# A change to a kernel

A Trainium2 kernel in raw Bass. Each change is traced through the code before it is run; then its result is given, and at the end why.

## The inputs

From the reference program:

~~~python
D_MODEL = 1024
BATCH = 1
SEQ = 256
DEPTH = 1
N_MIXERS = 4
CHUNK = 64
CONV_K = 5
PLE_DIM = 256
GDN_QK_HEADS = 8
GDN_V_HEADS = 16
GDN_HEAD_DIM = 128
GDN_KEY_WIDTH = GDN_QK_HEADS * GDN_HEAD_DIM
GDN_VAL_WIDTH = GDN_V_HEADS * GDN_HEAD_DIM
GDN_CONV_CH = 2 * GDN_KEY_WIDTH + GDN_VAL_WIDTH
GDN_IN = GDN_CONV_CH + GDN_VAL_WIDTH + 4 * GDN_V_HEADS
M2_D_INNER = 2 * D_MODEL
M2_HEAD_DIM = 64
M2_HEADS = M2_D_INNER // M2_HEAD_DIM
M2_GROUPS = 4
M2_HEADS_PER_GROUP = M2_HEADS // M2_GROUPS
M2_STATE = 128
M2_CONV_CH = M2_D_INNER + 2 * M2_GROUPS * M2_STATE
M2_IN = M2_D_INNER + M2_CONV_CH + 2 * M2_HEADS
HG_EXPAND = 128
HG_HEADS = D_MODEL // HG_EXPAND
HG_WIDTH = HG_HEADS * HG_EXPAND
HG_IN = 5 * HG_WIDTH
GLA_HEADS = 4
GLA_KEY_WIDTH = D_MODEL // 2
GLA_VAL_WIDTH = D_MODEL
GLA_K = GLA_KEY_WIDTH // GLA_HEADS
GLA_V = GLA_VAL_WIDTH // GLA_HEADS
GLA_GATE_RANK = 16
GLA_GATE_TEMP = 16.0
GLA_IN = 2 * GLA_KEY_WIDTH + 2 * GLA_VAL_WIDTH + 2 * GLA_GATE_RANK
def setup_inputs(seed=0):
    out = dict(first_inputs(seed))
    for name, value in second_inputs(seed + 1).items():
        if name != "x":
            out[name + "_2"] = value
    return out
def setup_inputs(seed=0):
    import zlib
    import numpy as np
    out = dict(_drawn_inputs(seed))
    spreads = {}
    factors = {'gdn_norm_w': 2.805,
     'moe_b_group': 8.0,
     'moe_b_router': 4.663,
     'e_norm_2': 2.729,
     'e_g_head_2': 4.725,
     'e_s_pool_2': 5.519,
     'o_norm_2': 3.845,
     'o_g_kv_2': 8.0,
     'o_g_q_2': 8.0,
     'o_g_k_2': 8.0}
    for name, (base, spread) in spreads.items():
        noise = np.random.default_rng([zlib.crc32(name.encode()), seed]).standard_normal(out[name].shape)
        drawn = base * np.exp(spread * noise) if base else spread * noise
        out[name] = jnp.asarray(drawn.astype(out[name].dtype))
    for name, factor in factors.items():
        out[name] = (out[name] * factor).astype(out[name].dtype)
    return out
~~~

## The kernel

This version passes the check below. Parts that the changes do not touch are left out, as marked.

~~~python
import numpy as np
import concourse.bass as bass
from concourse import mybir
F32 = mybir.dt.float32
ALU = mybir.AluOpType
ACT = mybir.ActivationFunctionType
AX, AXY = mybir.AxisListType.X, mybir.AxisListType.XY
P = 128
T = 256
NT = T // P
D = 1024
KT = D // P
UC = 256
QKH, VH, HD = 8, 16, 128
REP = VH // QKH
TAPS = 5
# ... lines 17 to 20 left out
CH, CD = 16, 64
IH, IDIM = 4, 64
CAP = 32
GRP = 4
STEPS = EXPERTS // GRP
OUT_SLOTS = ((3, 4, 5, 0), (1, 2, 3, 4))
OUT_BANKS = (0, 1, 3, 4)
RING = (6, 7, 8, 9, 10, 11, 12, 13, 14, 15, 16, 17, 5, 0, 1, 2, 3, 4)
SEL = 64
BUCKETS, MAXDIST = 32, 128
ALPHA = 2.0 ** 0.25
BIG = 1e30
LEVELS = (1, 2, 4, 8, 16, 32)
NSLOT = 18
# ... lines 35 to 50 left out
class Signal:
    def __init__(self, sem, base, step):
        self.sem, self.base, self.step, self.n = sem, base, step, 0
    def up(self):
        self.n += self.step
        return self.sem, self.step
# ... lines 57 to 59 left out
    def last(self):
        assert self.base + self.n > 0
        return self.sem, self.base + self.n
class Signals:
    def __init__(self, nc):
        self.nc, self.idle, self.lent = nc, {}, []
    def of(self, engine, name, step=1):
# ... lines 67 to 71 left out
    def stage_done(self):
        for key, signal in self.lent:
            self.idle[key].append((signal.sem, signal.base + signal.n))
# ... lines 75 to 77 left out
def constants():
# ... lines 79 to 81 left out
    half = P // 2
# ... lines 83 to 125 left out
class Build:
    def __init__(self, nc, ins, out):
        self.nc, self.ins, self.out = nc, ins, out
        self.signals = Signals(nc)
        self.multiplied = [Signal(nc.alloc_semaphore(f"slot{s}_multiplied"), 0, 1) for s in range(NSLOT)]
        self.arrived = [Signal(nc.alloc_semaphore(f"slot{s}_arrived"), 0, 16) for s in range(NSLOT)]
        self.stored = Signal(nc.alloc_semaphore("output_stored"), 0, 16)
        self.ps = nc.alloc_psum_tensor("ps", [P, 8, 512], F32)
        self.slots = nc.alloc_sbuf_tensor("slots", [P, 6, KT, UC], F32)
        self.warm = nc.alloc_sbuf_tensor("warm", [P, 8], F32)
        self.spill = nc.alloc_sbuf_tensor("spill", [P, 1], mybir.dt.int32)
        self.bias_rows = nc.dram_tensor("bias_rows", (CH, 2 * T), F32, kind="Internal").ap()
        self.x = nc.alloc_sbuf_tensor("x", [P, NT, D], F32)
        self.xt = nc.alloc_sbuf_tensor("xt", [P, KT, T], F32)
        self.yt = nc.alloc_sbuf_tensor("yt", [P, 16, T], F32)
# ... lines 141 to 160 left out
    def bank(self, b, n=512, at=0):
        return self.ps[:, b, at:at + n]
# ... lines 163 to 178 left out
    def fill(self, slot, unit):
        SP, filled = self.nc.sync, self.arrived[slot].n // 16
        if filled:
            SP.wait_ge(*self.multiplied[slot](filled))
        SP.dma_start(self.slot(slot), self.ins["wu"][unit]).then_inc(*self.arrived[slot].up())
    def project(self, lhs, units, halves, emptied=None, slots=(0, 1, 2, 3)):
        M, groups, done = self.nc.tensor, 4 // halves, []
        for i in range(units // halves):
            cg = i % groups
            if i >= groups:
                M.wait_ge(*emptied(i - groups + 1))
            for h in range(halves):
                s = slots[(i * halves + h) % len(slots)]
                M.wait_ge(*self.arrived[s](self.multiplied[s].n + 1))
# ... lines 193 to 197 left out
                q.then_inc(*self.multiplied[s].up())
            done.append(self.multiplied[s].last())
        return done
    def turn_tensor(self, src, ktiles, banks, turned, kept):
        M = self.nc.tensor
        n = len(banks)
        for j in range(ktiles // 2):
            if j >= n:
                M.wait_ge(*kept(j - n + 1))
            for k in range(2):
                for t in range(NT):
                    q = M.transpose(self.bank(banks[j % n], P, (2 * k + t) * P),
                                    src[:, t, (2 * j + k) * P:(2 * j + k + 1) * P], self.c["ident"])
            q.then_inc(*turned.up())
    def turn_scalar(self, dst, ktiles, banks, turned, kept, scale=None):
        A, n = self.nc.scalar, len(banks)
# ... lines 214 to 222 left out
    def gdn(self):
        al, g, new = self.alloc, Place(), self.signals.of
        H2, M8 = P // 2, [P, 2, 4, P // 2]
        g.wab, g.alog, g.dtb = al("wab", [P, KT, 64]), al("alog", [P, 32]), al("dtb", [P, 32])
        g.cw, g.nw = al("cw", [P, QKH, 4 * TAPS]), al("gdn_nw", [P, 1])
# ... lines 228 to 238 left out
        g.D, g.dm, g.at, g.mt, g.X, g.Y = (al(n, M8) for n in ("D", "dm", "at", "mt", "X", "Y"))
        g.att = [al(f"att{b}", M8) for b in range(2)]
# ... lines 241 to 247 stand in the diff
        g.lvt = self.c["levels"].rearrange("p (l n) -> p l n", l=len(LEVELS))
        g.halves = (slice(0, H2), slice(H2, P))
        g.step = ((0, 0), (1, 0), (1, 1), (0, 1))
        g.inputs, g.xt_in, g.common, g.constants, self.x_in = (
            new("SP", n, 16) for n in ("gate_inputs_in", "xt_in", "common_in", "delta_constants_in", "x_in"))
        (g.gates, g.sums, g.rows, g.q_done, g.v0_done, g.z0_done, g.unit_sums, g.v_turned, g.keys, g.o_turned, g.x0,
         g.ys, g.zx, g.zw, g.reads, g.us, g.avs, g.adds) = (
            new("PE", n) for n in ("gates", "gate_sums", "decay_rows", "q_projected", "v0_projected", "z0_projected",
# ... lines 256 to 258 left out
        (g.gate_exps, g.gate_ln, g.gate_kept, g.qk_kept, g.vr_kept, g.qk_silu, g.v_silu, g.z_silu, g.norm_ln, g.norms, g.z_kept,
         g.v_kept, g.k_kept, g.decays, g.x_kept, g.y_kept, g.u_kept, g.u2_kept, g.out_squares, g.out_ln,
         g.out_norms, self.y_made) = (
            new("ACT", n) for n in ("gate_exps", "gate_ln", "gate_kept", "qk_kept", "v_raw_kept", "qk_silu", "v_silu", "z_silu",
                                    "norm_ln", "norms", "z_kept", "v_kept", "k_kept", "decays", "x_kept", "y_kept",
                                    "u_kept", "u_scaled", "out_squares", "out_ln", "out_norms", "y_made"))
        (g.cleared, g.gate_s1, g.gate_abs, g.gate_g, g.gate_done, g.tap_qk, g.tap_v, g.qk_conv, g.v_conv, g.squared, g.unit, g.barred,
         g.a_made, g.w_step, g.w_made, g.attn_made, g.x_made, g.s_kept, g.r_made, g.oq_made, g.o_made, g.o_scaled) = (
            new("DVE", n) for n in ("raw_cleared", "gate_s1", "gate_abs", "gate_g", "gates_done", "qk_taps", "v_taps", "qk_convolved", "v_convolved",
# ... lines 268 to 273 stand in the diff
        self.gdn_tensor(g)
        self.gdn_scalar(g)
        self.gdn_vector(g)
        self.gdn_gpsimd(g)
    def gdn_sync(self, g):
        SP, I = self.nc.sync, self.ins
# ... lines 280 to 299 left out
        for h in range(QKH):
            self.fill(1, U_GDN + 3 * h + 4 if h + 1 < QKH else U_GOUT + 1)
            self.fill(2, U_GDN + 3 * h + 5 if h + 1 < QKH else U_GOUT + 3)
            if h + 3 < QKH + 1:
# ... lines 304 to 308 left out
    def gdn_tensor(self, g):
        M, c, bank, ps = self.nc.tensor, self.c, self.bank, self.ps
# ... lines 311 to 313 left out
        chunk = lambda x, cc: slice(cc * P + x * 64, cc * P + x * 64 + 64)
        tile = lambda cc: slice(cc * P, (cc + 1) * P)
        def project_half(h, j, part):
            s, n = j // 2, j % 2
            if part == 0:
                M.wait_ge(*self.arrived[s](h + 1))
# ... lines 320 to 325 left out
                if j in (2, 3):
                    M.wait_ge(*(g.qk_kept(2 * (h + 1) + n + 1) if h + 1 < QKH else g.z_kept(2 * (h - 1) + n + 1)))
                if j > 3:
                    M.wait_ge(*g.vr_kept(2 * h + n + 1))
            for k in range(4 * part, 4 * part + 4):
                if j < 4:
                    q = M.matmul(bank(n, T), self.slots[:, s, k, n * P:(n + 1) * P], self.xt[:, k, :],
                                 start=(k == 0), stop=(k == KT - 1))
                else:
                    q = M.matmul(bank(n, UC), g.xp[:, k, tile(n)], self.slots[:, s, k, :],
                                 start=(k == 0), stop=(k == KT - 1))
            if part == 1:
# ... lines 338 to 347 stand in the diff
            M.wait_ge(*g.masked(5 * h + l))
            if l == 1:
# ... lines 350 to 383 left out
        def solve(h, n):
            cc, w = g.step[n]
            if n == 0:
                M.wait_ge(*g.x_made(9 * h + 9))
                M.wait_ge(*g.v_kept(h + 1))
# ... lines 389 to 393 left out
            for v in range(REP):
# ... lines 395 to 399 left out
        def attend(h, n):
# ... lines 401 to 403 left out
            for v in range(REP):
# ... lines 405 to 408 left out
        def add_state(h, n):
# ... lines 410 to 412 left out
            elif h > 0:
# ... lines 414 to 417 left out
        def unit_sums(h):
            M.wait_ge(*g.squared(h + 1))
            M.wait_ge(*g.barred(h + 1))
            M.matmul(bank(2), c["ones"], g.sq[:, :, :].rearrange("p z t -> p (z t)"), start=True, stop=True).then_inc(
# ... lines 422 to 428 stand in the diff
            q.then_inc(*g.v_turned.up())
        def keys(h):
# ... lines 431 to 439 left out
                    q = M.matmul(ps[hx[x], 3, 256 + cc * P:256 + (cc + 1) * P], cv[:, 1, chunk(x, cc)], kq, start=True,
                                 stop=True, skip_group_check=True)
# ... lines 442 to 449 stand in the diff
            q.then_inc(*g.o_turned.up())
# ... lines 451 to 460 left out
        for cc in range(2):
# ... lines 462 to 465 left out
        for j in range(2):
            for part in range(2):
                project_half(0, j, part)
# ... lines 469 to 482 left out
        decay_rows(0)
        for j in range(2):
            for part in range(2):
                project_half(1, j, part)
        unit_sums(0)
        keys(0)
        first_x(0)
# ... lines 490 to 506 stand in the diff
            if level:
# ... lines 508 to 528 stand in the diff
            if ahead:
                unit_sums(h + 1)
            if level:
# ... lines 532 to 553 stand in the diff
            if level:
# ... lines 555 to 564 stand in the diff
                level_z(h, 5)
# ... lines 566 to 578 stand in the diff
                project_half(h + 2, 1, 0)
            if ahead:
                first_x(h + 1)
            if level:
                turn_v(h)
            if h + 2 < QKH:
# ... lines 585 to 604 stand in the diff
        def decay(h, cc):
            A.wait_ge(*g.barred(h + 1))
# ... lines 607 to 612 left out
        def keep_qk(h, j):
            A.wait_ge(*(g.q_done(h + 1) if j == 0 else self.multiplied[0](h + 1)))
# ... lines 615 to 617 left out
        def keep_vr(h, j):
            A.wait_ge(*(g.v0_done(h + 1) if j == 0 else self.multiplied[1](h + 1)))
# ... lines 620 to 627 left out
        def keep_u(h, n):
# ... lines 629 to 631 left out
            if n < 3:
                if h == 0 and n == 0:
                    A.wait_ge(*g.cleared2(1))
                for x in range(2):
                    for v in range(REP):
# ... lines 637 to 639 left out
        def silu(h):
            A.wait_ge(*g.qk_conv(2 * h + 2))
            A.activation(g.cn[:, 0:2], g.cn[:, 0:2], ACT.Silu).then_inc(*g.qk_silu.up())
        def silu_v(h):
# ... lines 644 to 646 left out
            for cc in range(2):
                q = A.activation(g.vv[:, :, cc * P:(cc + 1) * P].rearrange("p v (x i) -> p v x i", x=2),
                                 self.chunks(g.cn[:, 2:4], cc), ACT.Silu)
# ... lines 650 to 666 stand in the diff
                A.wait_ge(*g.z_silu(h))
            A.activation(g.zr[:, cc], two(cc, UC), ACT.Copy).then_inc(*g.z_kept.up())
        def keep_v(h):
            A.wait_ge(*g.v_turned(h + 1))
            A.activation(g.vtm[h % 2][:, :, :, :].rearrange("p c v e -> p (c v e)"), bank(2), ACT.Copy).then_inc(
                *g.v_kept.up())
# ... lines 673 to 689 stand in the diff
            A.wait_ge(*g.o_turned(h + 1))
            src = bank(2).rearrange("p (c v x i) -> p c v x i", c=2, v=REP, x=2)
            y = self.yt[:, 2 * h:2 * h + 2, :]
            for cc in range(2):
                A.activation(self.chunks(y, cc), src[:, cc], ACT.Copy, scale=g.nw[:, 0:1]).then_inc(
                    *self.y_made.up())
# ... lines 696 to 723 left out
        for h in range(QKH + 1):
            level, step, ahead = h < QKH, h > 0, h + 1 < QKH
            if level:
# ... lines 727 to 732 stand in the diff
            if ahead:
                silu(h + 1)
# ... lines 735 to 738 left out
                keep_vr(h, 1)
                keep_y(h, 3)
# ... lines 741 to 746 stand in the diff
            if step:
                keep_u(h - 1, 2)
            if ahead:
                decay(h + 1, 1)
            if level:
# ... lines 752 to 757 stand in the diff
                keep_u(h - 1, 3)
            if ahead:
                keep_x(h + 1)
                keep_k(h + 1)
            if level:
# ... lines 763 to 771 stand in the diff
        by_cc = lambda a: a.rearrange("p a b i -> p a (b i)")
        eights = lambda a: a.rearrange("p a b i -> p (a b) i")
        wide = lambda n: self.c[n].unsqueeze(1).to_broadcast([P, 2, 256])
        def bars(h):
            V.wait_ge(*g.rows(h + 1))
            if h > 0:
                V.wait_ge(*g.attn_made(h))
            V.tensor_tensor(by_cc(g.dm), bank(2).rearrange("p (a n) -> p a n", a=2), wide("bars"),
                            ALU.subtract).then_inc(*g.barred.up())
        def conv(h, pair, tap):
# ... lines 782 to 786 left out
            for s in (2 * pair, 2 * pair + 1):
                src, w = g.raw[:, s, tap:tap + T], g.cw[:, h, s * TAPS + tap:s * TAPS + tap + 1]
                if tap == 0:
                    V.tensor_scalar(g.cn[:, s], src, w, None, ALU.mult).then_inc(*g.taps[pair].up())
                else:
                    V.wait_ge(*g.taps[pair](8 * h + 2 * (tap - 1) + s % 2 + 1))
                    q = V.scalar_tensor_tensor(g.cn[:, s], src, w, g.cn[:, s], ALU.mult, ALU.add)
# ... lines 794 to 840 left out
        def left(h, n):
            cc, w = g.step[n]
            V.wait_ge(*g.reads(3 * h + n))
            for v in range(REP):
                q = V.scalar_tensor_tensor(g.R[:, v, :], ps[:, 6, v * P:(v + 1) * P],
                                           g.neg[:, cc, w, 2 * h + v:2 * h + v + 1], g.vtm[h % 2][:, cc, v, :],
                                           ALU.mult, ALU.add)
            q.then_inc(*g.r_made.up())
            if n == 2:
# ... lines 850 to 863 stand in the diff
            V.wait_ge(*g.adds(3 * h + n + 1))
            if n == 0:
# ... lines 866 to 868 left out
            else:
                V.wait_ge(*g.s_kept(3 * h + n))
                for x in range(2):
                    for v in range(REP):
                        s = g.S[:, w ^ x, v, :]
                        q = V.scalar_tensor_tensor(s, s, g.eg[:, x, cc, w ^ x, 2 * h + v:2 * h + v + 1],
                                                   ps[:, 6, (2 * x + v) * P:(2 * x + v + 1) * P], ALU.mult, ALU.add)
            q.then_inc(*g.s_kept.up())
# ... lines 877 to 886 stand in the diff
                V.tensor_tensor(o, o, src, ALU.add).then_inc(*g.o_made.up())
        def out_scale(h):
            V.wait_ge(*g.out_norms(h + 1))
            V.wait_ge(*g.z_silu(h + 1))
            if h > 0:
# ... lines 892 to 899 stand in the diff
        V.wait_ge(*g.inputs(5))
        ab = bank(2, 128).rearrange("p (c z) -> p c z", c=2)
        V.tensor_tensor(g.s1[:, :, 0:32], ab[:, :, 0:32], g.dtb[:, :].unsqueeze(1).to_broadcast([P, 2, 32]), ALU.add)
# ... lines 903 to 907 left out
        V.scalar_tensor_tensor(g.s1[:, :, 0:32], g.s1[:, :, 0:32], 0.0, g.s2[:, :, 0:32], ALU.max, ALU.add)
# ... lines 909 to 920 left out
        V.tensor_tensor(pair(g.ss), bank(4, 64), pair(g.lb), ALU.add).then_inc(*g.gate_g.up())
# ... lines 922 to 928 left out
        bars(0)
        squares(0)
        apply_unit(0)
        triangles(0)
        attention(0)
# ... lines 934 to 942 stand in the diff
                conv(h + 1, 0, 2)
            if step:
                state(h - 1, 0)
                out(h - 1, 0)
            if ahead:
# ... lines 948 to 950 left out
            if ahead:
# ... lines 952 to 954 left out
            if ahead:
# ... lines 956 to 963 left out
            if step:
# ... lines 965 to 970 stand in the diff
                conv(h, 1, 3)
# ... lines 972 to 980 left out
            if ahead:
                triangles(h + 1)
            if step:
# ... lines 984 to 991 stand in the diff
        def spread(h):
# ... lines 993 to 1012 left out
        for h in range(QKH):
            for l in range(1, 6):
                mask(h, l)
                if l == 1 and h + 2 < QKH:
                    spread(h + 2)
    def moe(self):
        al, g, new = self.alloc, Place(), self.signals.of
# ... lines 1020 to 1041 left out
        g.half = lambda b: self.bank(b).rearrange("p (k s) -> p k s", k=KT // 2)
# ... lines 1043 to 1055 left out
        g.spill_in, g.spill_hidden, g.spill_turned, g.spill_downed, g.spill_over, g.spill_silu, g.spill_kept, \
            g.spill_made, g.spill_share = (
                Signal(self.nc.alloc_semaphore(n), 0, step) for n, step in (
# ... lines 1059 to 1079 left out
    def moe_sync(self, g):
        SP, I = self.nc.sync, self.ins
        SP.wait_ge(*self.y_made(2 * QKH))
# ... lines 1083 to 1088 left out
        SP.wait_ge(*self.multiplied[4](2))
# ... lines 1090 to 1096 left out
        for s in range(6):
            self.fill(s, U_PE + s)
# ... lines 1099 to 1110 stand in the diff
        M.wait_ge(*g.loaded(4))
        for t in range(NT):
# ... lines 1113 to 1140 left out
        def arrived(i, j):
            slots = [RING[(12 * i + 4 * j + e) % NSLOT] for e in range(GRP)]
            for s in slots:
                M.wait_ge(*self.arrived[s](self.multiplied[s].n + 1))
# ... lines 1145 to 1147 left out
        for i in range(STEPS):
            for half in range(2):
                slots = arrived(i, half)
# ... lines 1151 to 1155 left out
                for k in range(KT // 2):
                    for e in range(GRP):
# ... lines 1158 to 1161 left out
                        if k == KT // 2 - 1:
                            q.then_inc(*self.multiplied[slots[e]].up())
# ... lines 1164 to 1179 left out
            slots = arrived(i, 2)
# ... lines 1181 to 1184 left out
            for b in range(2):
                for f in range(FT):
                    for e in range(GRP):
# ... lines 1188 to 1191 left out
                        if b == 1 and f == FT - 1:
                            q.then_inc(*self.multiplied[slots[e]].up())
# ... lines 1194 to 1197 left out
    def moe_scalar(self, g):
        A = self.nc.scalar
# ... lines 1200 to 1207 left out
        A.activation(g.xg[:, 0:4], g.half(0), ACT.Copy).then_inc(*g.xg_a.up())
        for i in range(STEPS):
# ... lines 1210 to 1212 left out
            A.activation(g.sg[:, :], self.bank(2, HID), ACT.Silu).then_inc(*g.silu.up())
# ... lines 1214 to 1216 left out
            if i + 1 < STEPS:
                A.wait_ge(*g.gathered_a(i + 2))
                A.activation(g.xg[:, 0:4], g.half(0), ACT.Copy).then_inc(*g.xg_a.up())
# ... lines 1220 to 1228 left out
        A, var = self.nc.scalar, stats[:, :, 13:14]
        A.wait_ge(*ready)
        A.activation(var, var, ACT.Ln, bias=self.col(1)).then_inc(*g.var_ln.up())
        A.wait_ge(*g.var_ln(n + 1))
        A.activation(var, var, ACT.Exp, scale=-0.5).then_inc(*g.var_exp.up())
    def norm_vector(self, g, row, var):
        V, st = self.nc.vector, g.stats
# ... lines 1236 to 1239 left out
        V.wait_ge(*g.step.last())
# ... lines 1241 to 1249 left out
        V.wait_ge(*g.step.last())
        V.wait_ge(*g.var_exp(row + 1))
        for t in range(NT):
            x = self.x[:, t]
            q = V.scalar_tensor_tensor(x, x, st[:, t, 13:14], g.rows[:, 1], ALU.mult, ALU.add)
        q.then_inc(*g.normed.up())
    def moe_vector(self, g):
        V, c, bank, m = self.nc.vector, self.c, self.bank, g.m
        NG = GROUPS + EXPERTS
        def v(q):
            q.then_inc(*g.step.up())
            V.wait_ge(*g.step.last())
        def first_of(o, x, mx, rank, n):
            v(V.tensor_tensor(o, x, mx.to_broadcast([P, NT, n]), ALU.is_equal))
            v(V.tensor_tensor(o, o, rank, ALU.mult))
# ... lines 1265 to 1276 stand in the diff
        r8 = c["rank8"].rearrange("p (t n) -> p t n", t=NT)
        lg, g1, e1, e2, o1, o2 = g.lg, g.g1, g.e1, g.e2, g.o1, g.o2
# ... lines 1279 to 1281 left out
        v(V.tensor_tensor(lg[:, :, :], bank(2, NT * NG).rearrange("p (t n) -> p t n", t=NT),
                          g.br[:, :].unsqueeze(1).to_broadcast([P, NT, NG]), ALU.add))
# ... lines 1284 to 1288 left out
        v(V.tensor_reduce(m[:, :, 1], e1[:, :, 0:GROUPS], AX, ALU.add))
# ... lines 1290 to 1293 left out
        for a, b in ((0, 1), (2, 3), (0, 2)):
            v(V.tensor_tensor(comb[:, :, a], comb[:, :, a], comb[:, :, b], ALU.add))
# ... lines 1296 to 1298 left out
        v(V.scalar_tensor_tensor(e2[:, :, :], o1[:, :, :], -BIG, e1[:, :, :], ALU.mult, ALU.add))
# ... lines 1300 to 1303 left out
        v(V.tensor_scalar(m[:, :, 5], m[:, :, 4], 1.0, None, ALU.add))
# ... lines 1305 to 1335 left out
        V.tensor_copy(g.xg[:, 4:8], g.half(1)).then_inc(*g.xg_v.up())
        for i in range(STEPS):
# ... lines 1338 to 1349 left out
            if i + 1 < STEPS:
                V.wait_ge(*g.gathered(i + 2))
                V.tensor_copy(g.xg[:, 4:8], g.half(1)).then_inc(*g.xg_v.up())
# ... lines 1353 to 1366 left out
        M, FT, bank = self.nc.tensor, HID // P, self.bank
# ... lines 1368 to 1390 left out
        A, FT = self.nc.scalar, HID // P
# ... lines 1392 to 1402 left out
        V = self.nc.vector
# ... lines 1404 to 1413 left out
    def moe_end_vector(self, g):
        V = self.nc.vector
# ... lines 1416 to 1421 left out
        V.wait_ge(*g.step.last())
        self.norm_vector(g, 1, g.var2)
        self.norm_scalar(g, g.stats, g.var2(1), 1)
    def embed(self):
        al, g, new = self.alloc, Place(), self.signals.of
# ... lines 1427 to 1432 left out
        SP, A, V = self.nc.sync, self.nc.scalar, self.nc.vector
# ... lines 1434 to 1443 left out
    def embed_tensor(self, g):
        M = self.nc.tensor
# ... lines 1446 to 1449 left out
        M.wait_ge(*self.arrived[4](self.multiplied[4].n + 1))
        wp = self.slots[:, 4].rearrange("p a b -> p (a b)").rearrange("p (f n) -> p f n", f=2)
        for cg in range(4):
# ... lines 1453 to 1457 left out
        q.then_inc(*self.multiplied[4].up())
        g.embedded = self.multiplied[4].last()
        g.projected = self.project(self.xt, 4, 1)
    def embed_scalar(self, g):
        A = self.nc.scalar
        A.activation(self.warm[:, 2:3], self.col(3), ACT.Ln)
        self.turn_scalar(self.xt, KT, [0, 1], g.turned, g.xt_kept)
        for cg in range(4):
            A.wait_ge(*g.projected[cg])
            A.activation(g.sg[:, cg], self.bank(cg).rearrange("p (t n) -> p t n", t=NT), ACT.Sigmoid).then_inc(
                *g.gates.up())
    def embed_vector(self, g):
        V = self.nc.vector
        for cg in range(4):
            V.wait_ge(*g.embedded)
            V.wait_ge(*g.gates(cg + 1))
            V.tensor_tensor(g.sg[:, cg], g.sg[:, cg], self.bank(4 + cg).rearrange("p (t n) -> p t n", t=NT),
                            ALU.mult).then_inc(*g.gated.up())
            V.wait_ge(*g.gated(cg + 1))
            xc = self.x[:, :, cg * UC:(cg + 1) * UC]
            V.tensor_tensor(xc, xc, g.sg[:, cg], ALU.add).then_inc(*self.embedded.up())
    def even(self):
        al, g, new = self.alloc, Place(), self.signals.of
# ... lines 1481 to 1518 left out
    def even_sync(self, g):
        SP, I = self.nc.sync, self.ins
        SP.wait_ge(*self.embedded(4))
        n = const_map("pool")[1]
        SP.wait_ge(*self.multiplied[4](self.arrived[4].n // 16))
        SP.dma_start(self.slots[:, 4].rearrange("p a b -> p (a b)")[:, 0:n], I["c_pool"]).then_inc(
# ... lines 1525 to 1538 left out
    def norm_rows_scalar(self, g, src, sq, width, eps):
        A, st = self.nc.scalar, g.st
# ... lines 1541 to 1543 left out
        A.wait_ge(*g.st_sq.last())
        A.activation(st[:, 0:NT], st[:, 0:NT], ACT.Ln, scale=1.0 / width, bias=self.col(eps)).then_inc(*g.st_ln.up())
        A.wait_ge(*g.st_ln.last())
        A.activation(st[:, 0:NT], st[:, 0:NT], ACT.Exp, scale=-0.5).then_inc(*g.st_exp.up())
    def even_tensor(self, g):
        M, c, bank = self.nc.tensor, self.c, self.bank
# ... lines 1550 to 1559 left out
        for i in range(2):
            for s in range(4):
                if i > 0:
                    M.wait_ge(*g.raw_kept(s + 1))
                M.wait_ge(*self.arrived[s](self.multiplied[s].n + 1))
# ... lines 1565 to 1568 left out
                q.then_inc(*self.multiplied[s].up())
# ... lines 1570 to 1577 left out
        g.projected = self.project(self.xt, 4, 1)
# ... lines 1579 to 1612 left out
        M.wait_ge(*self.arrived[4](self.multiplied[4].n + 1))
        M.wait_ge(*self.arrived[5](self.multiplied[5].n + 1))
        win = c["window"].rearrange("p (g s t) -> p g s t", g=4, s=NT)
        pw = self.slots[:, 5].rearrange("p a b -> p (a b)").rearrange("p (g f n) -> p g f n", g=4, f=2)
        for i in range(4):
# ... lines 1618 to 1622 left out
            q.then_inc(*(self.multiplied[4] if i == 3 else g.pooled).up())
# ... lines 1624 to 1630 left out
            q.then_inc(*(self.multiplied[5] if i == 3 else g.mixed).up())
# ... lines 1632 to 1638 left out
        g.out_done = self.project(self.yt, 8, 2, self.even_added)
    def project_on(self, g, n):
        M, done = self.nc.tensor, []
        for s in range(4):
            M.wait_ge(*g.kept(n + s - 3))
            M.wait_ge(*self.arrived[s](self.multiplied[s].n + 1))
# ... lines 1645 to 1649 left out
            q.then_inc(*self.multiplied[s].up())
            done.append(self.multiplied[s].last())
        return done
    def even_scalar(self, g):
        A, bank = self.nc.scalar, self.bank
# ... lines 1655 to 1664 left out
        for i in range(2):
# ... lines 1666 to 1673 left out
            A.activation(o, o, ACT.Silu).then_inc(*g.silu.up())
        for cg in range(4):
            A.wait_ge(*g.projected[cg])
# ... lines 1677 to 1688 left out
        for n in range(4, 20):
            A.wait_ge(*g.projected[n])
# ... lines 1691 to 1693 left out
            A.activation(dst, bank(i % 4).rearrange("p (t n) -> p t n", t=NT),
                         ACT.Silu if i < 8 else ACT.Copy).then_inc(*g.kept.up())
# ... lines 1696 to 1721 left out
    def even_vector(self, g):
        V, c, bank = self.nc.vector, self.c, self.bank
        def v(q):
            q.then_inc(*g.step.up())
            V.wait_ge(*g.step.last())
# ... lines 1727 to 1740 left out
        for i in range(2):
# ... lines 1742 to 1744 left out
            for s in range(4):
                V.wait_ge(*g.raw_kept(4 * i + s + 1))
                for tap in range(4):
                    for n in range(2):
                        j = 2 * s + n
                        o, src = g.qk[:, 8 * i + j, :], g.raw[:, j, tap:tap + T]
                        if tap == 0:
                            V.tensor_scalar(o, src, g.cws[:, j, 0:1], None, ALU.mult).then_inc(*g.tap.up())
                        else:
                            V.wait_ge(*g.tap(24 * i + 6 * s + 2 * (tap - 1) + n + 1))
                            V.scalar_tensor_tensor(o, src, g.cws[:, j, tap:tap + 1], o, ALU.mult, ALU.add).then_inc(
# ... lines 1756 to 1763 left out
        for t in range(NT):
# ... lines 1765 to 1773 left out
            for h in range(AH):
                src = bank(4 + h // 2, T, (h % 2) * T) if t == 1 else bank(6, P, h * P)
                q = V.scalar_tensor_tensor(w[:, h], src, AD ** -0.5, w[:, h], ALU.mult, ALU.mult,
                                           accum_out=mm[:, 2, t, h:h + 1])
# ... lines 1778 to 1790 left out
        for i in range(4):
            V.wait_ge(*(g.mix_done if i == 3 else g.mixed(i + 1)))
            cols = g.pj[:, 2, :, i * UC:(i + 1) * UC]
            V.tensor_tensor(cols, cols, bank(2 + i % 2).rearrange("p (t n) -> p t n", t=NT), ALU.mult).then_inc(
# ... lines 1795 to 1802 left out
        for i in range(4):
            V.wait_ge(*g.out_done[i])
            cols = self.x[:, :, i * UC:(i + 1) * UC]
            V.tensor_tensor(cols, cols, bank(i % 2).rearrange("p (t n) -> p t n", t=NT), ALU.add).then_inc(
                *self.even_added.up())
    def odd(self):
        al, g, new = self.alloc, Place(), self.signals.of
# ... lines 1810 to 1841 left out
        (g.xn_made, g.step, g.masked, g.squares, g.scaled, g.biased, g.maxed, g.out_made, g.added) = (
            new("DVE", n) for n in ("xn_made", "vector_step", "mask_made", "squares_made", "qk_scaled",
                                    "logits_biased", "maxima_made", "out_made", "odd_added"))
# ... lines 1845 to 1854 left out
    def odd_sync(self, g):
        SP, I = self.nc.sync, self.ins
# ... lines 1857 to 1864 left out
        for t in range(NT):
            src = bass.AP(self.bias_rows.tensor, P, [[1, P], [2 * T, CH], [1, (t + 1) * P]])
            SP.dma_start(g.tb[t][:, :, :], src).then_inc(*g.bias_in.up())
# ... lines 1868 to 1872 left out
    def odd_tensor(self, g):
        M, c, bank = self.nc.tensor, self.c, self.bank
# ... lines 1875 to 1880 left out
        M.wait_ge(*self.arrived[4](self.multiplied[4].n + 1))
        M.wait_ge(*self.arrived[5](self.multiplied[5].n + 1))
# ... lines 1883 to 1886 left out
        q.then_inc(*self.multiplied[5].up())
# ... lines 1888 to 1899 left out
        q.then_inc(*self.multiplied[4].up())
# ... lines 1901 to 1911 left out
        g.projected = self.project(self.xt, 8, 1, g.kept)
# ... lines 1913 to 1926 left out
        M.wait_ge(*self.arrived[4](self.multiplied[4].n + 1))
        expand(4)
        M.wait_ge(*self.arrived[5](self.multiplied[5].n + 1))
# ... lines 1930 to 1977 left out
        g.out_done = self.project(self.xt, 4, 1)
    def odd_scalar(self, g):
        A, bank = self.nc.scalar, self.bank
# ... lines 1981 to 2008 left out
        A.activation(g.s4[:, 0:NT], g.s4[:, 0:NT], ACT.Ln, scale=1.0 / UC, bias=self.col(0)).then_inc(*g.c_ln.up())
# ... lines 2010 to 2016 left out
        for i in range(8):
            A.wait_ge(*g.projected[i])
# ... lines 2019 to 2022 left out
        A.activation(g.pq[:, 1], g.pq[:, 1], ACT.Silu).then_inc(*g.z_silu.up())
# ... lines 2024 to 2058 left out
    def odd_vector(self, g):
        V, c, bank = self.nc.vector, self.c, self.bank
        def v(q):
            q.then_inc(*g.step.up())
            V.wait_ge(*g.step.last())
# ... lines 2064 to 2088 left out
        V.wait_ge(*g.projected[7])
        for n, src in ((0, g.pq[:, 0]), (1, g.kk)):
# ... lines 2091 to 2093 left out
            V.tensor_reduce(g.sh[:, n], tv, AX, ALU.add).then_inc(*g.squares.up())
            V.wait_ge(*g.squares(n + 1))
        V.wait_ge(*g.s_exp(1))
        for n, src in ((0, g.pq[:, 0]), (1, g.kk)):
# ... lines 2098 to 2102 left out
        for n in range(4 * NT + 1):
# ... lines 2104 to 2118 left out
            if n in (4, 8):
# ... lines 2120 to 2122 left out
                V.wait_ge(*g.z_silu(1))
# ... lines 2124 to 2128 left out
        for i in range(4):
            V.wait_ge(*g.out_done[i])
            cols = self.x[:, :, i * UC:(i + 1) * UC]
            V.tensor_tensor(cols, cols, self.two(i), ALU.add).then_inc(*g.added.up())
    def odd_gpsimd(self, g):
        G = self.nc.gpsimd
        G.wait_ge(*g.bias_in(2))
        for t in range(NT):
            S = (t + 1) * P
            G.wait_ge(*g.masked(2 * t + 2))
            for i in range(4):
                o = g.tb[t][:, 4 * i:4 * i + 4, :]
                G.tensor_tensor(o, o, g.mask[:, t, 0:S][:, ::-1].unsqueeze(1).to_broadcast([P, 4, S]),
                                ALU.add).then_inc(*g.bias_masked.up())
# ... lines 2143 to 2145 left out
def layout(I):
    A = {}
# ... lines 2148 to 2155 left out
        heads.append(np.stack([pack_units(q)[0, 0] for q in parts]))
    cols = lambda w: pack_units(w)[0]
# ... lines 2158 to 2200 left out
    I = {k: np.asarray(v) for k, v in inputs.items()}
    A = layout(I)
    for k in KEEP:
        A[k] = I[k]
# ... lines 2205 to 2214 left out
    A = arrays_of(inputs)
# ... lines 2216 to 2220 left out
~~~

## The check

Each version is built for the chip and then run in the instruction-level simulator with its race detector on. The run must end, and the outputs must be finite and agree with the reference within bounds. A version can fail by a data race, a semaphore race, a deadlock, NaN or inf, wrong values, a read of memory that it has not written, or a refusal by the build. The simulator fills memory that was never written with NaN and refuses most reads of bytes that still belong to an earlier tile. The race detector takes semaphore waits and drains, with what follows from them, as order. Queue order serves between TensorE's matmuls and transposes, except in the row-tile case below; on another engine it does not order a compute instruction's write after an earlier compute instruction's read, whatever the distance. It also counts as data races, when nothing orders them, two engines on one PSUM bank and 32-partition quadrant, reads included; two matmuls from different row tiles of one tiling mode into one bank and quadrant; and two Pool instructions in which different Q7 cores both read or both write the same 16 partitions, the cores being counted from each operand's start partition. A wait on an engine's compute instruction covers its earlier compute instructions. Most reads of SBUF or PSUM bytes last written under another tensor's name are refused, padding included.

## Change 1, to the kernel above

~~~diff
--- before.py
+++ after.py
@@ -241,7 +241,8 @@
         g.W = [al(f"W{b}", M8) for b in range(3)]
         g.ktm = [al(f"ktm{b}", [P, 2, P]) for b in range(2)]
         g.vtm = [al(f"vtm{b}", [P, 2, REP, P]) for b in range(2)]
-        g.zr, g.zs, g.o, g.os = (al(n, [P, 2, REP, P]) for n in ("zr", "zs", "o", "os"))
+        g.zr, g.os = (al(n, [P, 2, REP, P]) for n in ("zr", "os"))
+        g.o, g.zs = ([al(f"{n}{b}", [P, 2, REP, P]) for b in range(2)] for n in ("o", "zs"))
         g.S, g.U2 = al("S", [P, 2, REP, P]), al("U2", [P, 2, REP, P])
         g.R, g.U = al("R", [P, REP, P]), al("U", [P, REP, P])
         g.ost, g.junk = al("ost", [P, 4]), al("junk", [P, P])
@@ -268,6 +269,7 @@
                                     "squared", "unit_keys", "decay_barred", "a_made", "w_step", "w_made",
                                     "attn_made", "x_made", "state_kept", "rows_left", "queries_out", "out_summed",
                                     "out_scaled"))
+        self.out_done = new("PE", "out_projected")
         g.taps = (g.tap_qk, g.tap_v)
         g.cleared2, g.spread, g.masked = (new("POOL", n) for n in ("u2_cleared", "gates_spread", "level_masked"))
         self.gdn_sync(g)
@@ -338,10 +340,8 @@
                 q.then_inc(*(self.multiplied[s] if n == 1 else (g.q_done, g.v0_done, g.z0_done)[s]).up())
         def decay_rows(h):
             M.wait_ge(*g.spread(h + 1))
-            if h > 2:
-                M.wait_ge(*self.y_made(2 * (h - 3) + 2))
-            elif h > 0:
-                M.wait_ge(*(g.norm_ln(1) if h == 1 else g.v_kept(1)))
+            if h > 0:
+                M.wait_ge(*(g.norm_ln(1) if h == 1 else g.v_kept(h - 1)))
             M.matmul(bank(2), c["together"], g.D[:, :, :, :].rearrange("p a b i -> p (a b i)"), start=True,
                      stop=True).then_inc(*g.rows.up())
         def level_y(h, l):
@@ -422,7 +422,7 @@
                 *g.unit_sums.up())
         def turn_v(h):
             M.wait_ge(*g.v_silu(h + 1))
-            M.wait_ge(*(g.norm_ln(h + 2) if h + 1 < QKH else self.y_made(2 * (h - 1))))
+            M.wait_ge(*(self.y_made(2 * (h - 2) + 2) if h > 1 else g.norm_ln(h + 2)))
             for cc in range(2):
                 for v in range(REP):
                     q = M.transpose(bank(2, P, (cc * 2 + v) * P), g.vv[:, v, tile(cc)], ident)
@@ -442,8 +442,10 @@
             q.then_inc(*g.keys.up())
         def turn_out(h):
             M.wait_ge(*g.o_scaled(h + 1))
-            if h + 1 < QKH:
-                M.wait_ge(*g.v_kept(h + 2))
+            if h + 3 < QKH:
+                M.wait_ge(*g.norm_ln(h + 4))
+            else:
+                M.wait_ge(*(g.v_kept(h + 2) if h + 2 <= QKH else self.y_made(2 * (QKH - 1))))
             for cc in range(2):
                 for v in range(REP):
                     q = M.transpose(bank(2, P, (cc * 2 + v) * P), g.os[:, cc, v, :], ident)
@@ -490,17 +492,17 @@
         self.out_free = [g.z_kept(2 * QKH - 1), g.z_kept(2 * QKH), g.y_kept(5 * QKH), g.x_made(9 * QKH)]
         for h in range(QKH + 1):
             level, step, ahead, last = h < QKH, h > 0, h + 1 < QKH, h == QKH
-            if ahead:
-                decay_rows(h + 1)
             if level:
                 level_y(h, 1)
             if step:
                 solve(h - 1, 0)
+            if ahead:
+                decay_rows(h + 1)
             if level:
                 project_half(h, 2, 0)
                 level_z(h, 1)
             if last:
-                self.out_part(0, 0, 0)
+                self.out_part(0, 0)
             if step:
                 attend(h - 1, 0)
                 add_state(h - 1, 0)
@@ -508,21 +510,21 @@
                 project_half(h, 2, 1)
                 level_y(h, 2)
             if last:
-                self.out_part(0, 0, 1)
+                self.out_part(0, 1)
             if step:
                 read_state(h - 1, 1)
             if level:
                 project_half(h, 3, 0)
                 level_z(h, 2)
             if last:
-                self.out_part(0, 0, 2)
+                self.out_part(0, 2)
             if step:
                 solve(h - 1, 1)
             if level:
                 project_half(h, 3, 1)
                 level_y(h, 3)
             if last:
-                self.out_part(0, 0, 3)
+                self.out_part(0, 3)
             if step:
                 attend(h - 1, 1)
                 add_state(h - 1, 1)
@@ -532,22 +534,22 @@
                 project_half(h, 4, 0)
                 level_z(h, 3)
             if last:
-                self.out_part(1, 0, 0)
-                self.out_part(1, 0, 1)
+                self.out_part(1, 0)
+                self.out_part(1, 1)
             if step:
                 read_state(h - 1, 2)
             if level:
                 project_half(h, 4, 1)
                 level_y(h, 4)
             if last:
-                self.out_part(1, 0, 2)
+                self.out_part(1, 2)
             if step:
                 solve(h - 1, 2)
             if level:
                 project_half(h, 5, 0)
                 level_z(h, 4)
             if last:
-                self.out_part(1, 0, 3)
+                self.out_part(1, 3)
             if step:
                 attend(h - 1, 2)
                 add_state(h - 1, 2)
@@ -555,10 +557,12 @@
                 project_half(h, 5, 1)
                 level_y(h, 5)
             if last:
-                self.out_part(2, 0, 0)
-                self.out_part(2, 0, 1)
+                self.out_part(2, 0)
+                self.out_part(2, 1)
             if step:
                 read_state(h - 1, 3)
+            if h > 1:
+                turn_out(h - 2)
             if h + 2 < QKH:
                 project_half(h + 2, 0, 0)
             if level:
@@ -566,13 +570,13 @@
             if ahead:
                 keys(h + 1)
             if last:
-                self.out_part(2, 0, 2)
+                self.out_part(2, 2)
             if step:
                 solve(h - 1, 3)
             if h + 2 < QKH:
                 project_half(h + 2, 0, 1)
             if last:
-                self.out_part(2, 0, 3)
+                self.out_part(2, 3)
             if step:
                 attend(h - 1, 3)
             if h + 2 < QKH:
@@ -585,20 +589,41 @@
                 project_half(h + 2, 1, 1)
             if last:
                 for part in range(4):
-                    self.out_part(3, 0, part)
-            if step:
-                turn_out(h - 1)
-    def out_part(self, cg, half, part):
-        M, s, t = self.nc.tensor, OUT_SLOTS[half][cg], part // 2
+                    self.out_part(3, part)
+        M.wait_ge(*self.y_made(2 * QKH - 2))
+        for cg in range(3):
+            self.out_rest(0, cg, 0, 6)
+        turn_out(QKH - 1)
+        self.out_rest(0, 3, 0, 6)
+        M.wait_ge(*self.y_made(2 * QKH))
+        for cg in range(4):
+            self.out_rest(0, cg, 6, KT)
+        for cg in range(4):
+            self.out_rest(1, cg, 0, KT)
+        self.projected = [self.out_done(2), self.out_done(4)] + [self.multiplied[OUT_SLOTS[1][cg]].last() for cg in (1, 3)]
+    def out_bank(self, t, cg):
+        return self.bank(OUT_BANKS[2 * t + cg // 2], UC, cg % 2 * UC)
+    def out_part(self, cg, part):
+        M, s, t = self.nc.tensor, OUT_SLOTS[0][cg], part // 2
         if part == 0:
             M.wait_ge(*self.arrived[s](self.multiplied[s].n + 1))
-            if half == 0:
-                M.wait_ge(*self.out_free[cg])
+        if part % 2 == 0 and cg % 2 == 0:
+            M.wait_ge(*self.out_free[2 * t + cg // 2])
         for k in range(4 * (part % 2), 4 * (part % 2) + 4):
-            q = M.matmul(self.bank(OUT_BANKS[cg], UC, t * UC), self.yt[:, half * KT + k, t * P:(t + 1) * P],
-                         self.slots[:, s, k, :], start=(half == 0 and t == 0 and k == 0),
-                         stop=(half == 1 and k == KT - 1), skip_group_check=True)
+            q = M.matmul(self.out_bank(t, cg), self.yt[:, k, t * P:(t + 1) * P], self.slots[:, s, k, :],
+                         start=(cg % 2 == 0 and k == 0), stop=False, skip_group_check=True)
         if part == 3:
+            q.then_inc(*self.multiplied[s].up())
+    def out_rest(self, t, cg, first, end):
+        M, s = self.nc.tensor, OUT_SLOTS[1][cg]
+        if t == 0 and first == 0:
+            M.wait_ge(*self.arrived[s](self.multiplied[s].n + 1))
+        for k in range(first, end):
+            q = M.matmul(self.out_bank(t, cg), self.yt[:, KT + k, t * P:(t + 1) * P], self.slots[:, s, k, :],
+                         start=False, stop=(k == KT - 1), skip_group_check=True)
+        if end == KT and t == 0:
+            q.then_inc(*self.out_done.up())
+        elif end == KT:
             q.then_inc(*self.multiplied[s].up())
     def gdn_scalar(self, g):
         A, bank, two, col, ps, hx = self.nc.scalar, self.bank, self.two, self.col, self.ps, g.halves
@@ -650,17 +675,22 @@
             q.then_inc(*g.v_silu.up())
         def silu_z(h):
             A.wait_ge(*g.z_kept(2 * h + 2))
-            if h > 0:
-                A.wait_ge(*g.o_scaled(h))
-            A.activation(g.zs[:, :, :, :], g.zr[:, :, :, :], ACT.Silu).then_inc(*g.z_silu.up())
+            if h > 1:
+                A.wait_ge(*g.o_scaled(h - 1))
+            A.activation(g.zs[h % 2][:, :, :, :], g.zr[:, :, :, :], ACT.Silu).then_inc(*g.z_silu.up())
         def unit(h):
+            n = h - 3
             A.wait_ge(*g.unit_sums(h + 1))
             if h > 0:
                 A.wait_ge(*g.unit(h))
             A.activation(g.rn[:, :, :], two(2), ACT.Ln, bias=col(0)).then_inc(*g.norm_ln.up())
+            if n >= 0:
+                out_ln(n)
             A.wait_ge(*g.norm_ln(h + 1))
             A.activation(g.rn[:, 0], g.rn[:, 0], ACT.Exp, scale=-0.5, bias=col(2))
             A.activation(g.rn[:, 1], g.rn[:, 1], ACT.Exp, scale=-0.5).then_inc(*g.norms.up())
+            if n >= 0:
+                out_exp(n)
         def keep_z(h, cc):
             A.wait_ge(*(g.z0_done(h + 1) if cc == 0 else self.multiplied[2](h + 1)))
             if h > 0:
@@ -673,17 +703,21 @@
         def keep_k(h):
             A.wait_ge(*g.attn_made(h + 1))
             A.activation(g.ktm[h % 2][:, :, :], two(3, 2 * P), ACT.Copy).then_inc(*g.k_kept.up())
-        def out_norm(h):
+        def out_squares(h):
             A.wait_ge(*g.o_made(4 * h + 4))
+            if h > 0:
+                A.wait_ge(*g.o_scaled(h))
             for cc in range(2):
                 for v in range(REP):
                     n = 2 * cc + v
                     if n > 0 or h > 0:
                         A.wait_ge(*g.out_squares(4 * h + n))
-                    A.activation(g.junk[:, :], g.o[:, cc, v, :], ACT.Square, accum_out=g.ost[:, n:n + 1]).then_inc(
+                    A.activation(g.junk[:, :], g.o[h % 2][:, cc, v, :], ACT.Square, accum_out=g.ost[:, n:n + 1]).then_inc(
                         *g.out_squares.up())
+        def out_ln(h):
             A.wait_ge(*g.out_squares(4 * h + 4))
             A.activation(g.ost[:, :], g.ost[:, :], ACT.Ln, scale=1.0 / HD, bias=col(0)).then_inc(*g.out_ln.up())
+        def out_exp(h):
             A.wait_ge(*g.out_ln(h + 1))
             A.activation(g.ost[:, :], g.ost[:, :], ACT.Exp, scale=-0.5).then_inc(*g.out_norms.up())
         def keep_out(h):
@@ -727,6 +761,8 @@
                 keep_y(h, 1)
             if step:
                 keep_u(h - 1, 0)
+            if h > 1:
+                out_squares(h - 2)
             if level:
                 keep_vr(h, 0)
                 keep_y(h, 2)
@@ -741,6 +777,9 @@
             if ahead:
                 unit(h + 1)
                 decay(h + 1, 0)
+            else:
+                out_ln(h - 2)
+                out_exp(h - 2)
             if level:
                 keep_z(h, 0)
                 keep_y(h, 4)
@@ -752,6 +791,8 @@
                 keep_z(h, 1)
                 keep_y(h, 5)
                 silu_v(h)
+            if h > 1:
+                keep_out(h - 2)
             if h + 2 < QKH:
                 keep_qk(h + 2, 0)
             if step:
@@ -763,9 +804,10 @@
                 keep_v(h)
             if h + 2 < QKH:
                 keep_qk(h + 2, 1)
-            if step:
-                out_norm(h - 1)
-                keep_out(h - 1)
+        out_squares(QKH - 1)
+        out_ln(QKH - 1)
+        out_exp(QKH - 1)
+        keep_out(QKH - 1)
     def gdn_vector(self, g):
         V, bank, ps, hx, c = self.nc.vector, self.bank, self.ps, g.halves, self.c
         flat = lambda a: a.rearrange("p a b i -> p (a b i)")
@@ -850,14 +892,14 @@
                 V.wait_ge(*g.o_made(4 * h + 2))
             if n == 3:
                 V.wait_ge(*g.o_made(4 * h + 1))
-            if n == 1 and h > 0:
-                V.wait_ge(*g.o_scaled(h))
+            if n == 1 and h > 1:
+                V.wait_ge(*g.o_scaled(h - 1))
             for v in range(REP):
                 qs, e = ps[:, 6, 256 + v * P:256 + (v + 1) * P], g.egc[:, cc, w, 2 * h + v:2 * h + v + 1]
                 if n == 1:
-                    q = V.tensor_scalar(g.o[:, cc, v, :], qs, e, None, ALU.mult)
+                    q = V.tensor_scalar(g.o[h % 2][:, cc, v, :], qs, e, None, ALU.mult)
                 else:
-                    q = V.scalar_tensor_tensor(g.o[:, cc, v, :], qs, e, g.o[:, cc, v, :], ALU.mult, ALU.add)
+                    q = V.scalar_tensor_tensor(g.o[h % 2][:, cc, v, :], qs, e, g.o[h % 2][:, cc, v, :], ALU.mult, ALU.add)
             q.then_inc(*g.oq_made.up())
         def state(h, n):
             cc, w = g.step[n]
@@ -877,10 +919,10 @@
         def out(h, n):
             cc, w = g.step[n]
             V.wait_ge(*g.avs(4 * h + n + 1))
-            o, src = g.o[:, cc].rearrange("p v e -> p (v e)"), bank(7, 256, 256)
+            o, src = g.o[h % 2][:, cc].rearrange("p v e -> p (v e)"), bank(7, 256, 256)
             if n == 0:
-                if h > 0:
-                    V.wait_ge(*g.o_scaled(h))
+                if h > 1:
+                    V.wait_ge(*g.o_scaled(h - 1))
                 V.tensor_copy(o, src).then_inc(*g.o_made.up())
             else:
                 V.wait_ge(*g.oq_made(3 * h + n))
@@ -892,8 +934,8 @@
                 V.wait_ge(*g.o_turned(h))
             for cc in range(2):
                 for v in range(REP):
-                    q = V.scalar_tensor_tensor(g.os[:, cc, v, :], g.o[:, cc, v, :], g.ost[:, 2 * cc + v:2 * cc + v + 1],
-                                               g.zs[:, cc, v, :], ALU.mult, ALU.mult)
+                    q = V.scalar_tensor_tensor(g.os[:, cc, v, :], g.o[h % 2][:, cc, v, :],
+                                               g.ost[:, 2 * cc + v:2 * cc + v + 1], g.zs[h % 2][:, cc, v, :], ALU.mult, ALU.mult)
             q.then_inc(*g.o_scaled.up())
         V.memset(g.raw[:, :, :], 0.0).then_inc(*g.cleared.up())
         V.wait_ge(*g.gates(1))
@@ -934,9 +976,9 @@
         for h in range(QKH + 1):
             level, step, ahead = h < QKH, h > 0, h + 1 < QKH
             if ahead:
-                bars(h + 1)
                 conv(h + 1, 0, 0)
                 conv(h + 1, 0, 1)
+                bars(h + 1)
             if level:
                 update(h, 1)
             if ahead:
@@ -965,6 +1007,8 @@
                 left(h - 1, 2)
             if ahead:
                 apply_unit(h + 1)
+            if h > 1:
+                out_scale(h - 2)
             if level:
                 conv(h, 1, 2)
                 update(h, 4)
@@ -984,8 +1028,7 @@
                 out(h - 1, 3)
             if ahead:
                 attention(h + 1)
-            if step:
-                out_scale(h - 1)
+        out_scale(QKH - 1)
     def gdn_gpsimd(self, g):
         G = self.nc.gpsimd
         by_cc = lambda a: a.rearrange("p a b i -> p a (b i)")
@@ -1099,12 +1142,6 @@
     def moe_tensor(self, g):
         M, bank, c = self.nc.tensor, self.bank, self.c
         FT, NG = HID // P, GROUPS + EXPERTS
-        M.wait_ge(*self.y_made(2 * QKH))
-        g.projected = []
-        for cg in range(4):
-            for part in range(4):
-                self.out_part(cg, 1, part)
-            g.projected.append(self.multiplied[OUT_SLOTS[1][cg]].last())
         M.wait_ge(*g.normed(1))
         self.turn_tensor(self.x, KT, [0, 1], g.turned, g.xt_kept)
         M.wait_ge(*g.xt_kept(4))
@@ -1265,12 +1302,12 @@
             v(V.tensor_reduce(m[:, :, 7], o, AX, ALU.max))
             v(V.tensor_tensor(o, o, m[:, :, 7].unsqueeze(2).to_broadcast([P, NT, n]), ALU.is_equal))
         V.wait_ge(*self.x_in(1))
-        for i in range(4):
-            V.wait_ge(*g.projected[i])
-            cols = slice(i * UC, (i + 1) * UC)
-            V.scalar_tensor_tensor(
-                self.x[:, :, cols], self.x[:, :, cols], ALPHA, bank(OUT_BANKS[i]).rearrange("p (t n) -> p t n", t=NT),
-                ALU.mult, ALU.add).then_inc(*g.x_added.up())
+        for t in range(NT):
+            for j in range(2):
+                V.wait_ge(*self.projected[2 * t + j])
+                x = self.x[:, t, j * 512:(j + 1) * 512]
+                V.scalar_tensor_tensor(x, x, ALPHA, bank(OUT_BANKS[2 * t + j]), ALU.mult, ALU.add).then_inc(
+                    *g.x_added.up())
         V.wait_ge(*g.x_added(4))
         self.norm_vector(g, 0, g.var)
         r4 = c["rank4"].rearrange("p (t n) -> p t n", t=NT)
~~~

### Trace

1. Hunks in order.
 - Buffers: `g.o` and `g.zs` become lists of two `[P, 2, REP, P]` F32 tiles. `zr` and `os` stay single.
 - A PE signal `self.out_done` is added.
 - `decay_rows`, `turn_v` and `turn_out` get new waits for bank 2.
 - In the PE loop `decay_rows(h+1)` moves behind `solve(h-1,0)`, and `turn_out(h-2)` moves before `keys(h+1)`.
 - `out_part` is split by t, and `out_rest` is added after the loop (banks 0, 1, 3, 4).
 - ACT: `silu_z`, `unit`, and `out_norm` split into squares, ln and exp, two heads behind.
 - DVE: `left`, `out` and `out_scale` use parity, and `bars` moves behind two convs.
 - moe: the second half of the projection is removed, and the residual add goes by t.

2. Bank 2 order on PE in iteration h is `decay_rows(h+1)`, `unit_sums(h+1)`, `turn_out(h-2)`, `turn_v(h)`.
 - `decay_rows(H)` follows `turn_v(H-2)`. It waits `v_kept(H-1)`, which is `keep_v(H-2)`. For H=1 it follows `unit_sums(0)` and waits `norm_ln(1)`. For H=7, `v_kept(6)` is `keep_v(5)`. Closed.
 - `unit_sums(h+1)` waits `barred(h+2)`, the DVE read of the decay rows.

3. `turn_out(n)` with n=h-2:
 - n=0 at h=2 waits `norm_ln(4)`, the Ln of `unit(3)`.
 - n=4 at h=6 waits `norm_ln(8)`, the Ln of `unit(7)`.
 - n=5 at h=7 has no unit sums ahead. It follows `turn_v(6)` and waits `v_kept(7)`.
 - n=6 waits `v_kept(8)`.
 - n=7 waits `y_made(14)`, both increments of `keep_out(6)`.
 Every case names the reader of the preceding tenant.

4. `turn_v(h)`: h=0 waits `norm_ln(2)` and h=1 waits `norm_ln(3)`, both after `unit_sums(h+1)`. h=2 waits `y_made(2)`, `keep_out(0)`. h=7 waits `y_made(12)`, `keep_out(5)`. Bank 2 holds no simultaneous PE write and ACT read.

5. Two-deep buffers.
 - `silu_z(h)` writes `zs[h % 2]`, last read by `out_scale(h-2)`, which makes `o_scaled` h-1. It waits exactly that for h > 1.
 - `out(h,0)` and `left(h,1)` wait `o_scaled(h-1)` too. The square reads of ACT come before that through `out_norms`.
 - `ost` stays single. `out_squares(h)` waits `o_scaled(h)`, the reader `out_scale(h-1)`.
 - `junk` is ordered by `out_squares(4h+n)`.
 - `os` is protected by `o_turned(h)` in `out_scale`.
 - Each parity is written by `out(h,0)` for cc=0 and `left(h,1)` for cc=1 before any accumulate. The reads find their own name.

6. Are all norm calls made once, in order?
 - `out_squares(h-2)` runs for h=2..8, giving heads 0..6, then 7 after the loop.
 - `unit(h+1)` has n=h-2. Heads 0..4 get ln and exp there for h=2..6, and `unit(0..2)` give negative n.
 - The `else` at h=7 and h=8 gives heads 5 and 6. Head 7 follows the loop.
 - `out_ln` waits `out_squares(4h+4)` and `out_exp` waits `out_ln(h+1)`. The counts agree.

7. Is there a cycle in iteration h?
 - DVE `out_scale(h-2)` needs `out_norms(h-1)`. At h=7 and h=8 that comes from the `else` on ACT; for h=2..6 it comes from ACT `unit(h+1)`, and that from PE `unit_sums(h+1)`, which stands before `turn_out(h-2)`. `apply_unit(h+1)` already required the same chain.
 - `out_scale` also needs `o_turned(h-2)`, made in iteration h-1.
 - `turn_v(h)` needs `keep_out(h-2)`. Ahead of it on ACT are `keep_z(h,1)`, `keep_y(h,5)` and `silu_v(h)`. Their PE producers are earlier than `turn_out`, and `turn_v` already waited `v_silu`. No cycle.

8. The move of `decay_rows(h+1)` behind `level_y(h,1)` and `solve(h-1,0)`: the first needs Pool's `masked`, the second needs `x_made(9h)` and `v_kept(h)`, all from earlier work. Pool's order is `mask(h,1)` then `spread(h+2)`. Even if spread waits for `rows(h+2)`, of Pool's work `level_y(h,1)` needs only the mask already issued. DVE's two convs before `bars` use raw rows kept in the previous iteration. Closed on the printed lines; the first lines of `conv` are left out.

9. Projection banks.
 - `out_bank(t, cg)` gives t=0: banks 0 and 1, t=1: banks 3 and 4, with cg odd in columns 256..511, since `OUT_BANKS[2 * t + cg // 2]` runs over (0,1,3,4).
 - For cg=0, part 0 waits `out_free[0]` (bank 0) and part 2 waits `out_free[2]`, `y_kept(40)` (bank 3). For cg=2, part 0 waits `out_free[1]` (bank 1) and part 2 waits `out_free[3]`, `x_made(72)` (bank 4). The index matches the bank each time.
 - Bank 3 is entered earlier than before. Its keys half was read by `keep_k(7)`, which precedes `keep_y(7,5)` on ACT, so `y_kept(40)` covers it.
 - Whether `solve` or `attend` write banks 3 or 4 is left out. The printed state readers use 6 and 7.

10. Written bits: cg=0 and cg=2 start with k=0 per bank, which clears the whole bank's bits in all quadrants, as the Trainium skill's PSUM page says of `first_mm`. The odd cg, without start, overwrites its clear columns first and then adds. `out_rest` always has start False, and no other tenant enters these banks in between. Each sum is 8+6+2 products. Closed.

11. yt reads: `out_part` uses rows 0..7. `turn_v(7)` has waited `y_made(12)`, rows 0..11. `out_rest(0,cg,0,6)` uses rows 8..13 behind `y_made(14)`. Rows 14 and 15, and all of t=1, come behind `y_made(16)`.

12. Slots: `OUT_SLOTS[1]` is (1,2,3,4). `arrived[s]` is awaited once at t=0, first=0, and `multiplied` rises once at the end of t=1, so the last read is covered. Slots 3 and 4 need their refill before `turn_out(7)` now. Would that refill stand behind `SP.wait_ge(*self.y_made(2 * QKH))` in `moe_sync`? That would hang, since `out_rest(0,2,0,6)` precedes `turn_out(7)`. `gdn_sync` refills 1 and 2 with output units already, and has undisclosed lines after them. The lines placing 3 and 4 are left out, so no fault follows.

13. Residual: `out_done` rises at t=0, cg 0..3, so (2) closes bank 0 and (4) closes bank 1. Slots 2 and 4 close banks 3 and 4. DVE reads a 512-wide bank into `x[:, t, j*512...]`, which matches. PE then writes only other banks, and `turn_tensor` on 0 and 1 waits `normed(1)`. One PSUM operand per DVE instruction is legal. `out_done` crosses into moe exactly as `y_made` does.

14. Space grows by 2 × 2048 = 4096 bytes per partition; the total cannot be formed.

15. The riskiest new access is the write of `turn_out(h-2)` into bank 2, closed by `norm_ln(h+2)` and at the end by `v_kept` and `y_made(14)`. The remaining doubt is the unseen refill of slots 3 and 4 and the unseen space total. The forecast is a pass.

Verdict before the run: it passes the check (chance of passing: 82 in 100).

### Result

The version passed the check. It also gave the right result on a Trainium2 chip.

## Why change 1 passed

A near version failed with a data race:

~~~text
PsumBankConflict: PSUM bank conflict (core 0): DVE READ(ps) and the earlier PE WRITE(ps) both use PSUM bank 3, partitions 0-31, and nothing orders them: the earlier instruction is PE instruction #2948 and engine DVE is only synchronized with PE instructions through #2938.
Prior Instruction I-3638 :  PE Matmult out=[dt.float32@ps_set+1792:[[4096, 128], [1, 256]]] in=[dt.float32@slots_set+4352:[[12288, 128], [1, 256]], dt.float32@yt_set+2432:[[4096, 128], [1, 128]]] start_tensor_calc=False stop_tensor_calc=False tile_size=(128, 128) tile_position=(0, 0) 
[cut]
~~~

From that version to this one:

~~~diff
--- before.py
+++ after.py
@@ -601,4 +601,5 @@
         for cg in range(4):
             self.out_rest(1, cg, 0, KT)
+        self.projected = [self.out_done(2), self.out_done(4)] + [self.multiplied[OUT_SLOTS[1][cg]].last() for cg in (1, 3)]
     def out_bank(self, t, cg):
         return self.bank(OUT_BANKS[2 * t + cg // 2], UC, cg % 2 * UC)
@@ -1304,5 +1305,5 @@
         for t in range(NT):
             for j in range(2):
-                V.wait_ge(*(self.out_done(2 * j + 2) if t == 0 else self.multiplied[OUT_SLOTS[1][2 * j + 1]](2)))
+                V.wait_ge(*self.projected[2 * t + j])
                 x = self.x[:, t, j * 512:(j + 1) * 512]
                 V.scalar_tensor_tensor(x, x, ALPHA, bank(OUT_BANKS[2 * t + j]), ALU.mult, ALU.add).then_inc(
~~~

The easiest break was the DVE residual add reading bank 3 while PE still sums t=1 there. `self.projected` takes slot 2's target with `.last()`, right after `out_rest(1, cg, 0, KT)`. By then `multiplied[2]` has risen 8 times in the head loop and once in `out_rest(1, 1, ...)`, so the wait asks for the ninth rise.

The near version waited on `self.multiplied[OUT_SLOTS[1][2 * j + 1]](2)`. For j=0 that is slot 2 at count 2, met since head 1. For j=1 it is slot 4, used once by `out_part` and once by `out_rest`, so 2 was right there.

The message fits. Output offset 1792 is bank 3 plus 256 columns (cg=1), slots offset 4352 is slot 2, k=1, and yt offset 2432 is row 9, t=1: a matmul of `out_rest(1, 1, 0, KT)`. #2938 is likely the last t=0 matmul, known through `out_done(4)`; 8 matmuls of cg=0 and k=0 of cg=1 then lead to #2948.

The deciding rule is in the code: a count on a reused signal must include its earlier rises. That DVE and PE on one bank and quadrant need order is in the message and the Trainium skill's PSUM page. The near version on a chip: not run.

The trace in hindsight. Step 13 decided it: "Slots 2 and 4 close banks 3 and 4" is true, but it never counts slot 2's 9 rises.

False steps:
- Step 10, "Each sum is 8+6+2 products": only t=0; t=1 is 8+8.
- Step 11, "all of t=1, come behind `y_made(16)`": `out_part` parts 2 and 3 read rows 0..7 of t=1 earlier, behind `y_made(12)`.
- Step 12, "Slots 3 and 4 need their refill before `turn_out(7)`": only slot 3 does; `out_rest(0, 3, 0, 6)` with slot 4 follows it.

Steps 8, 9, 12 and 14 rested on left-out lines. The pass settles their doubts for the simulator: Pool order, tenants of banks 3 and 4, slot refills and space. The right chip result shows this program completes there.

To carry over. When a consumer's wait moves onto a semaphore that earlier loops also raise, count every earlier rise, slot by slot. The same literal can be right for one slot and stale for another.
